# A change to a kernel

A Trainium2 kernel in raw Bass. Each change is traced through the code before it is run; then its result is given, and at the end why.

## The inputs

From the reference program:

~~~python
D_MODEL = 2048
BATCH = 1
SEQ = 256
DEPTH = 1
DEC_BATCH = 1
DEC_SEQ = 32
PAST_LEN = 128
CHUNK = 64
D_CONV = 1024
CONV_WIDTH = 31
N_HEADS = 16
N_KV_HEADS = 4
HEAD_DIM = 64
GROUP = N_HEADS // N_KV_HEADS
D_ATTN = N_HEADS * HEAD_DIM
KV_DIM = N_KV_HEADS * HEAD_DIM
D_MIX = D_CONV + D_ATTN
IN_COLS = 2 * D_CONV + D_ATTN + 2 * KV_DIM
ROT_DIM = HEAD_DIM // 4
ROPE_THETA = 500000.0
WINDOW = 128
WINDOW_CHUNKS = WINDOW // CHUNK
N_MEM = 256
MEM_HEADS = 4
MEM_HEAD_DIM = 128
D_MEM = MEM_HEADS * MEM_HEAD_DIM
PEER_HEADS = 8
N_KEYS = 128
N_EXPERTS = N_KEYS * N_KEYS
PEER_DK = 256
PEER_TOPK = 16
PEER_BLOCK = 256
EPS = 1e-6
NEG = -1e30
kernel_name = "hymba_conformer_swa_peer_stream_step"
~~~

The reference program's inputs, by name, type and shape:

~~~text
x_prompt: float32 [1, 256, 2048]
x_sample: float32 [1, 32, 2048]
mem_prompt: float32 [1, 256, 2048]
cache_conv: float32 [1, 1, 30, 1024]
cache_swa_k: float32 [1, 1, 128, 4, 64]
cache_swa_v: float32 [1, 1, 128, 4, 64]
cache_mem_k: float32 [1, 1, 256, 4, 128]
cache_mem_v: float32 [1, 1, 256, 4, 128]
norm_mix_g: float32 [1, 2048]
w_in: float32 [1, 2048, 3584]
conv_dw_w: float32 [1, 31, 1024]
conv_dw_b: float32 [1, 1024]
conv_ln_g: float32 [1, 1024]
conv_ln_b: float32 [1, 1024]
swa_sinks: float32 [1, 16]
w_out: float32 [1, 2048, 2048]
norm_cross_g: float32 [1, 2048]
norm_mem_g: float32 [1, 2048]
w_cq: float32 [1, 2048, 512]
w_ck: float32 [1, 2048, 512]
w_cv: float32 [1, 2048, 512]
w_co: float32 [1, 512, 2048]
norm_ffn_g: float32 [1, 2048]
peer_wq: float32 [1, 2048, 2048]
peer_subkeys: float32 [1, 8, 2, 128, 128]
peer_u: float32 [1, 16384, 2048]
peer_v: float32 [1, 16384, 2048]
norm_final_g: float32 [2048]
~~~

## The kernel

This version passes the check below. Parts that the changes do not touch are left out, as marked.

~~~python
from contextlib import ExitStack, contextmanager
import concourse.bass as bass
import numpy as np
from concourse import mybir
F32 = mybir.dt.float32
F32R = mybir.dt.float32r
U32 = mybir.dt.uint32
ALU = mybir.AluOpType
ACT = mybir.ActivationFunctionType
AX = mybir.AxisListType
ds = bass.ds
P = 128
D = 2048
DT = D // P
NP_, NS = 256, 32
N = NP_ + NS
MEM = 256
# ... lines 18 to 37 left out
RAW = 4
# ... lines 39 to 58 left out
SAMPLE_UNIT, SAMPLE_PAIR = 16, 8
PAIR_ORDER = (0, 1, 4, 2, 5, 3, 6, 7, 8)
PICKS = 32
DC = D // 512
PQ_PARTS = {3: (0, 0), 4: (0, 1), 5: (1, 0), 6: (1, 1), 8: (2, 0), 9: (2, 1), 10: (3, 0), 11: (3, 1), 14: (8, 0)}
PQ_TOP, PQ_EXP, PQ_GATES = {6: 0, 11: 1}, {7: 0, 12: 1}, {7: 0, 12: 1}
PQ_PACK = {9: 0, 14: 1}
PQ_SUMS = {12: 8, 13: 8}
PARTS = {4: (8, 1), 5: (9, 0), 7: (9, 1), 12: (4, 0), 15: (4, 1), 17: (5, 0), 20: (5, 1), 29: (10, 0), 32: (10, 1), 35: (11, 0),
         37: (11, 1), 44: (6, 0), 47: (6, 1), 49: (7, 0), 52: (7, 1), 63: (12, 0), 65: (12, 1), 68: (13, 0), 71: (13, 1),
         79: (14, 0), 81: (14, 1), 84: (15, 0), 87: (15, 1), 101: (16, 0), 105: (16, 1), 109: (17, 0), 113: (17, 1)}
TOP = {7: 4, 20: 2, 37: 5, 52: 3, 71: 6, 87: 7, 113: 8}
EXP = {n + 1: p for n, p in TOP.items()}
GATES = {n + 2: p for n, p in TOP.items()}
PACK = {24: 2, 56: 3}
SUM_UNITS = ((1, 1), (1, 2), (1, 3), (0, 1), (1, 4), (1, 5), (0, 2), (0, 3), (1, 6), (1, 7), (0, 4), (0, 5), (0, 6), (0, 7))
SUMS = {0: 16, 1: 16, 11: 16, 23: 8, 24: 4, 25: 8, 27: 8, 28: 4, 41: 16, 43: 16, 55: 4, 56: 8, 57: 4, 59: 8, 60: 4, 61: 4,
        73: 8, 74: 4, 75: 8, 76: 4, 77: 8, 89: 4, 91: 8, 93: 4, 95: 8, 97: 4, 99: 4}
WIDE_SUMS = 3
DOT_SLOTS = list(range(10, 71, 4)) + [78, 82, 86, 90] + list(range(92, 116, 2))
A_DOTS = {n: g for g, n in enumerate(DOT_SLOTS)}
A_GELUS = {24: 0, 40: 1, 56: 2, 72: 3, 92: 4, 100: 5, 108: 6, 116: 7}
A_CHUNK = 4
WRITES = ((1, 0), (1, 1), (1, 2), (1, 3), (0, 0), (0, 1), (1, 4), (1, 5), (0, 2), (0, 3), (1, 6), (1, 7), (0, 4), (0, 5), (0, 6), (0, 7))
# ... lines 83 to 89 stand in the diff
V_ADDS = {V_GELU + 1 + 13 * n // 8: n for n in range(PICKS)}
BLK = 8
NBLK = 128 // BLK
C_ID, C_ONE, C_IOTA, C_ROT, C_COS, C_SIN, C_TOK = 0, 128, 256, 384, 512, 800, 1088
C_W = 1091
Q_GMIX, Q_GCROSS, Q_GMEM, Q_GFFN, Q_GFIN, Q_CW, Q_CB, Q_LG, Q_LB, Q_SINK = 0, 16, 32, 48, 64, 80, 328, 336, 344, 352
Q_W = 364
def own_ring(g):
    return g % 2 if g < K16 else (g - K16) % 3
def ring_users(g):
    return [k for k in range(g + 1) if own_ring(k) == own_ring(g)]
class Own:
    def __init__(self, eng, sem):
        self.eng, self.sem, self.n, self.it = eng, sem, 0, 0
    def done(self, ins, by=1):
        ins.then_inc(self.sem, by)
        self.n += by
    def wait(self, back=0):
        self.eng.wait_ge(self.sem, self.it + self.n - back)
    @contextmanager
    def loop(self, i, start, end, per):
        n0 = self.n
        self.it = (i - start) * per
        yield
        assert self.n - n0 == per, (self.n - n0, per)
        self.n, self.it = n0 + per * (end - start), 0
# ... lines 116 to 130 left out
def build(nc, dr):
    swa = swa_units()
    ctx = ExitStack()
    with ctx:
        def sb(where, name, shape, dt=F32):
            return where.enter_context(nc.sbuf_tensor(name, shape, dt))
        def sem(name):
            return ctx.enter_context(nc.semaphore(name))
# ... lines 139 to 142 left out
        hT = sb(ctx, "hT", [P, DT, N])
# ... lines 144 to 153 left out
        wl = sb(ctx, "wl", [P, RAW, DT, P], F32R)
        with ExitStack() as o:
            memsq, memT = sb(o, "memsq", [P, DT, MEM]), sb(o, "memT", [P, DT, MEM])
        wh = sb(ctx, "wh", [P, RAW, DT, P], F32R)
        root = sb(ctx, "root", [P, N])
# ... lines 159 to 161 left out
        sqsum = sb(ctx, "sqsum", [P, N])
        sqt = sb(ctx, "sqt", [P, N])
# ... lines 164 to 207 left out
                ring = sb(o, "ring", [P, 2, D])
# ... lines 209 to 217 left out
                ring_a0 = sb(o, "ring_a0", [P, D])
# ... lines 219 to 225 left out
            same = sb(u, "same", [P, 2, HEADS, K16])
# ... lines 227 to 254 left out
        with v:
# ... lines 256 to 258 left out
            ah = sb(v, "ah", [P, 2, BLK, NP_], F32R)
            sb(v, "over_hbg", [P, 64])
            al = sb(v, "al", [P, 2, BLK, NP_], F32R)
        acc = ctx.enter_context(nc.psum_tensor("acc", [P, 4, 512], F32))
        mis = ctx.enter_context(nc.psum_tensor("mis", [P, 4, 512], F32))
# ... lines 264 to 267 left out
        banks = [[tile[:, c, :] for c in range(DC)] for tile in (acc, mis)]
        spare = hT[:].rearrange("p a n -> p (a n)")
        part3, sres = spare[0:NS, 0:D], spare[0:NS, D:2 * D]
        ssq, sroot, srstd, stmp = sqt[:, 0:16], sqt[:, 16:20], sqt[:, 20:24], sqt[:, 24:28]
        def bcast(ap, n, axis):
            return ap.unsqueeze(axis).broadcast_to(list(ap.shape[:axis]) + [n] + list(ap.shape[axis:]))
        const_in, par_in = sem("const_in"), sem("par_in")
        mem_in = [sem(f"mem_in{n}") for n in range(4)]
        x_in = [sem(f"x_in{n}") for n in range(4)]
        xg_ready = sem("xg_ready")
        mem_sq, mem_ready, mem_stat = sem("mem_sq"), sem("mem_ready"), sem("mem_stat")
        raw_in = [sem(f"raw_in{n}") for n in range(RAW)]
        hi_done, lo_done, slot_used = sem("hi_done"), sem("lo_done"), sem("slot_used")
        acc_free = sem("acc_free")
        split_hi, split_lo = sem("split_hi"), sem("split_lo")
        sq_done, sq_used = sem("sq_done"), sem("sq_used")
        stat_done, root_done, rstd_done = sem("stat_done"), sem("root_done"), sem("rstd_done")
        pool_own, dve_own = sem("pool_own"), sem("dve_own")
        gate_done, sig_done, sgr_done = sem("gate_done"), sem("sig_done"), sem("sgr_done")
        hist_in, cache_in, conv_dve = sem("hist_in"), sem("cache_in"), sem("conv_dve")
        hist_zero, eps_ready, early_out, top_ready = sem("hist_zero"), sem("eps_ready"), sem("early_out"), sem("top_ready")
        vt_done, vt_out = sem("vt_done"), sem("vt_out")
        rot_done, rope_done = sem("rot_done"), sem("rope_done")
        ln_stat, ln_mean, ln_sq, ln_var, ln_root, ln_scaled, silu_done = (
            sem("ln_stat"), sem("ln_mean"), sem("ln_sq"), sem("ln_var"), sem("ln_root"), sem("ln_scaled"), sem("silu_done"))
        sinks_ready, ln_added, ln_used = sem("sinks_ready"), sem("ln_added"), sem("ln_used")
        def att_sems(tag):
            names = ("score", "negmax", "prob", "norm", "turned", "turnout", "value", "valhi", "vallo")
# ... lines 296 to 301 stand in the diff
        pick_in = [sem("pick_in0"), sem("pick_in1")]
        dot_done, sgelu_done, sact_ready, vsum_done = sem("dot_done"), sem("sgelu_done"), sem("sact_ready"), sem("vsum_done")
        hst_turned, hst_copied, hst_out, hst_in = sem("hst_turned"), sem("hst_copied"), sem("hst_out"), sem("hst_in")
        res_turned, part_in, part_sum = sem("res_turned"), sem("part_in"), sem("part_sum")
        routed, exp_done = sem("routed"), sem("exp_done")
        zeroed, zero_out, cells_ready = sem("zeroed"), sem("zero_out"), sem("cells_ready")
        xn_ready, xn_free, sums_ready = sem("xn_ready"), sem("xn_free"), sem("sums_ready")
        xs4_ready, own_ready, packed_in = sem("xs4_ready"), sem("own_ready"), sem("packed_in")
        pick_a_in = [sem("pick_a_in0"), sem("pick_a_in1"), sem("pick_a_in2")]
        dot_a_done, gelu_a_done, h_a_out = sem("dot_a_done"), sem("gelu_a_done"), sem("h_a_out")
        scattered = [sem("scattered0"), sem("scattered1")]
        half_out, gelu_done, h_out = sem("half_out"), sem("gelu_done"), sem("h_out")
        hg_in, prod_done, ah_done, act_ready = sem("hg_in"), sem("prod_done"), sem("ah_done"), sem("act_ready")
        pv_done, fin_in = sem("pv_done"), sem("fin_in")
        fin_sq, fin_sum, fin_root, y_ready, ys_ready = sem("fin_sq"), sem("fin_sum"), sem("fin_root"), sem("y_ready"), sem("ys_ready")
        ys_out = sem("ys_out")
        out_done = sem("out_done")
        def slot_no(base, i, s, stride=4):
            return base + stride * i + s
        def mem_step(part):
            return part // 2 if part < 2 * MEM_TWICE else part - MEM_TWICE
        def swa_scores(k, un):
            lo, t0, g = un["lo"], un["t0"], un["g"]
            rows = slice(lo, lo + HD)
# ... lines 326 to 337 left out
        def swa_result(un):
            rows, t = slice(un["lo"], un["lo"] + HD), 8 + un["t0"]
            src = mis[rows, 3, 0:4 * un["nq"]].rearrange("p (t q) -> p t q", t=4)
            at = (rows, slice(t, t + 4), slice(un["q0"], un["q0"] + un["nq"]))
# ... lines 342 to 349 left out
        def _(sp):
            sp.dma_start(par[:], dr["par"]).then_inc(par_in, 16)
            for n in range(4):
                sp.dma_start(hT[:, 4 * n:4 * n + 4, :], dr["xT"][:, 4 * n:4 * n + 4, :]).then_inc(x_in[n], 16)
# ... lines 354 to 359 left out
            def stream(name, base, start, n_iters):
                with sp.Fori(start, n_iters) as i:
                    for s in range(4):
                        sp.wait_ge(slot_used, slot_no(base, i, s) - RAW + 1)
                        sp.dma_start(raw[:, s], dr[name][4 * i + s]).then_inc(raw_in[s], 16)
            stream("w_mix", GLU0, 1, 5)
            sp.wait_ge(slot_used, VKQ0)
# ... lines 367 to 371 left out
            for b in range(NBLK):
                if b % 4 == 0:
                    sp.wait_ge(slot_used, MEM0 + b // 4 + 1)
# ... lines 375 to 390 left out
            for n in range(120, 128):
                sp.wait_ge(slot_used, U0 + n - RAW + 1)
# ... lines 393 to 406 left out
            def v_iteration(i, last):
                for s in range(16):
                    b = 2 * i + s // 8
                    sp.wait_ge(slot_used, slot_no(V0, i, s, 16) - RAW + 1)
                    sp.dma_start(raw[:, s % 4], dr["v"][16 * i + s]).then_inc(raw_in[s % 4], 16)
                    if last and s >= 8:
                        continue
# ... lines 414 to 425 left out
            sp.wait_ge(slot_used, V0)
            sp.dma_start(gfb[:], dr["gfin"]).then_inc(fin_in, 16)
            v_iteration(NBLK // 2 - 1, True)
            for n, t in enumerate((1, 0)):
                for c in range(DC):
                    sp.wait_ge(y_ready, DC * n + c + 1)
                    sp.dma_start(dr["yp"][t, :, 512 * c:512 * c + 512], yout[:, t, 512 * c:512 * c + 512]).then_inc(out_done, 16)
            sp.wait_ge(early_out, 16 * 7)
            sp.wait_ge(out_done, 16 * 2 * DC)
            sp.wait_ge(ys_out, 16)
        @block.scalar
        def _(act):
            def hi_next(base, i, s, stride=4):
                n = s + AHEAD
                act.wait_ge(raw_in[n % 4], 16 * (base // 4 + (stride // 4) * i + n // 4 + 1))
                act.activation(wh[:, n % 4], raw[:, n % 4], ACT.Copy).then_inc(hi_done, 1)
# ... lines 442 to 445 left out
            def norm_root(n, src, which, count, cols=N):
# ... lines 447 to 449 left out
                act.activation(root[:, 0:cols], src[:, 0:cols], ACT.Sqrt, bias=eps[:, 0:1], scale=1.0 / D).then_inc(root_done, 1)
            act.wait_ge(par_in, 16)
            for t in range(DT):
                if t % 4 == 0:
                    act.wait_ge(x_in[t // 4], 16)
                if t == 4:
                    act.wait_ge(raw_in[0], 16)
                    act.activation(wh[:, 0], raw[:, 0], ACT.Copy).then_inc(hi_done, 1)
                split(xh[:, t, :], hT[:, t, :], par[:, Q_GMIX + t:Q_GMIX + t + 1])
            act.wait_ge(raw_in[1], 16)
            act.activation(wh[:, 1], raw[:, 1], ACT.Copy).then_inc(hi_done, 1)
            def glu_iteration(i, first=False, last=False):
                for s in range(4):
                    if not (last and s >= 4 - AHEAD):
                        hi_next(GLU0, i, s)
                    if last:
                        for t in range(4 * s, 4 * s + 4):
                            act.activation(xg[:, t, :], hT[:, t, :], ACT.Copy, scale=par[:, Q_GMIX + t:Q_GMIX + t + 1]).then_inc(xg_ready, 1)
# ... lines 468 to 476 left out
            glu_iteration(3, last=True)
            act.wait_ge(lo_done, VKQ0)
            act.sem_inc(hi_done, OUT0 - VKQ0)
            for n in range(4):
                at = slice(4 * n, 4 * n + 4)
                act.wait_ge(mem_in[n], 16)
                act.activation(memsq[:, at, :], memT[:, at, :], ACT.Square).then_inc(mem_sq, 1)
# ... lines 484 to 492 left out
            def attention(A, hooks):
                S, units, n = A["sems"], A["units"], len(A["units"])
                for k in range(n + 4):
                    if k in hooks:
                        hooks[k]()
                    if 0 <= k - 3 < n:
# ... lines 499 to 502 left out
                        R = un["rows"]
                        for m, (a, ln, _) in enumerate(un["pieces"]):
                            last = act.activation(probT[0:ln, 2 * m:2 * m + un["subs"], 0:R],
                                                  mis[0:ln, 2, 256 * m:256 * m + P * un["subs"]].rearrange("p (j r) -> p j r", r=P)[:, :, 0:R], ACT.Copy)
                        last.then_inc(S["turnout"], 1)
# ... lines 508 to 511 left out
                    if k < n:
                        un, r = units[k], k % 2
                        R = un["rows"]
# ... lines 515 to 517 left out
                        for j in range(un["subs"]):
                            last = act.activation(prob[0:R, k % 3, 256 * j:256 * j + un["nk"]], mis[0:R, r, 256 * j:256 * j + un["nk"]], ACT.Exp,
                                                  bias=small[0:R, r, 2 + j:3 + j], scale=A["scale"], accum_out=small[0:R, r, 6 + j:7 + j])
                        if A is SWA:
                            last = act.activation(small[:, r, 8:8 + un["subs"]], small[:, r, 4:4 + un["subs"]], ACT.Exp)
                        last.then_inc(S["prob"], 1)
            def ln_squares():
                act.wait_ge(ln_mean, 2)
                for c in range(4):
                    if c >= 2:
                        act.wait_ge(ln_used, c - 1)
                    act.activation(sqb[:, c % 2], y[:, 2 * c:2 * c + 2, :], ACT.Square).then_inc(ln_sq, 1)
            def ln_rootf():
                act.wait_ge(ln_var, 1)
                act.activation(root[:], acc[:, 1, 0:N], ACT.Sqrt, bias=eps[:, 0:1], scale=1.0 / CONV).then_inc(ln_root, 1)
# ... lines 533 to 552 left out
            act.wait_ge(slot_used, OUT0)
            act.wait_ge(early_out, 16 * 7)
            with act.Fori(0, 4) as i:
                for s in range(4):
                    hi_next(OUT0, i, s)
                    act.wait_ge(acc_free, slot_no(OUT0, i, s) + 5)
                    split(one(bh[:, ds(4 * i + s, 1), :]), one(hT[:, ds(4 * i + s, 1), :]), par[:, ds(Q_GCROSS + 4 * i + s, 1)])
            def cross_exp(h):
# ... lines 561 to 564 left out
                for t, (rows, src) in enumerate(((P, mis[:, 0, 0:MEM]), (P, mis[:, 0, MEM:2 * MEM]), (NS, sample_bank(h)[0:NS, 0:MEM]))):
                    last = act.activation(cprob[0:rows, r, MEM * t:MEM * t + MEM], src, ACT.Exp, bias=small[0:rows, r, 3 + t:4 + t],
                                          scale=P ** -0.5, accum_out=small[0:rows, r, 6 + t:7 + t])
                last.then_inc(cr["prob"], 1)
# ... lines 569 to 572 left out
                act.activation(probT[:].rearrange("p a b -> p (a b)"), mis[:, 2, :], ACT.Copy)
                act.activation(probS[:].rearrange("p a b -> p (a b)"), sample_bank(h)[:, MEM:MEM + 2 * NS], ACT.Copy).then_inc(cr["turnout"], 1)
            def cross_hi(h):
                act.wait_ge(cr["value"], h + 1)
                act.activation(ch[:, h, :], mis[:, 3, 0:N], ACT.Copy).then_inc(cr["valhi"], 1)
            hi_next(CQ0, 0, 0)
            norm_root(2, mis[:, 3], stat_done, 1)
            hi_next(CQ0, 0, 1)
            cross_exp(0)
            hi_next(CQ0, 0, 2)
            cross_turnout(0)
            cross_exp(1)
            cross_hi(0)
            hi_next(CQ0, 0, 3)
            cross_turnout(1)
            cross_exp(2)
            cross_hi(1)
            hi_next(CO0, 0, 0)
            cross_turnout(2)
            cross_hi(2)
            cross_exp(3)
            hi_next(CO0, 0, 1)
            cross_turnout(3)
            cross_hi(3)
# ... lines 597 to 602 stand in the diff
                for s in range(4):
                    if first and s == 0:
                        hi_next(PQ0, 0, 0)
                        hi_next(PQ0, 0, 1)
                        norm_root(3, mis[:, 2], stat_done, 2)
                    elif not (first and s == 1):
                        hi_next(PQ0, i, s)
                    if i == 3 and s == 3:
                        normal_hi()
                    if s > 0:
                        pq_scores(i, s - 1)
                    elif i > 0:
                        pq_scores(i - 1, 3)
                    if 4 * i + s in PQ_EXP:
                        softmax_exp(PQ_EXP[4 * i + s])
                    if 4 * i + s in PQ_PACK:
                        pack_rows(PQ_PACK[4 * i + s])
            def normal_hi():
                for j in range(DT):
                    if j % 4 == 0:
                        act.wait_ge(xn_ready, j // 4 + 1)
                        if j < 12:
                            act.wait_ge(xn_free, j // 4 + 1)
                        else:
                            act.wait_ge(slot_used, U0)
                    split(xuh[:, j, :], xn[:, j, 0:NU], par[:, Q_GFFN + j:Q_GFFN + j + 1])
            def pq_scores(i, s):
                act.wait_ge(pq_score, 4 * i + s + 1)
                h = 2 * i + s // 2
                rows = slice(NS * (h % 4), NS * (h % 4) + NS)
# ... lines 633 to 660 left out
            def half_evac(q):
                act.wait_ge(slot_used, U0 + 2 * q + 2)
# ... lines 663 to 678 left out
            def gelu_a(c):
                at = slice(A_CHUNK * c, A_CHUNK * c + A_CHUNK)
# ... lines 681 to 708 left out
            def act_hi(b, r):
                act.wait_ge(prod_done, b + 1)
                act.activation(ah[:, r], gin[:], ACT.Copy).then_inc(ah_done, 1)
# ... lines 712 to 715 left out
            def v_iteration(i, last, hook=None):
                for s in range(16):
                    if not (last and s >= 16 - AHEAD):
                        hi_next(V0, i, s, 16)
                    if s % 8 == 4 and not (last and s > 8):
                        act.wait_ge(h_out, 16 * 32)
                        act_hi(2 * i + s // 8 + 1, (s // 8 + 1) % 2)
                    if hook:
                        hook(s)
            def pick_gelu(s):
                if s == V_GELU % 16:
                    act.wait_ge(dot_done, PICKS)
                    act.activation(hs[:, 1, :], hs[:, 0, :], ACT.Gelu).then_inc(sgelu_done, 1)
            with act.Fori(0, V_GELU // 16) as i:
                v_iteration(i, False)
            v_iteration(V_GELU // 16, False, hook=pick_gelu)
            with act.Fori(V_GELU // 16 + 1, NBLK // 2 - 1) as i:
                v_iteration(i, False)
            v_iteration(NBLK // 2 - 1, True)
            def final_root(n, rows):
                act.activation(sroot[0:rows, n:n + 1], ssq[0:rows, 12 + n:13 + n], ACT.Sqrt, bias=eps[0:rows, 0:1],
                               scale=1.0 / D).then_inc(fin_root, 1)
            act.wait_ge(part_sum, 5)
# ... lines 739 to 746 stand in the diff
                final_root(t, P)
        @block.vector
        def _(dve):
            own = Own(dve, dve_own)
            def lo_next(base, i, s, stride=4):
                n = s + AHEAD
                dve.wait_ge(hi_done, slot_no(base, i, s, stride) + AHEAD + 1)
                dve.tensor_tensor(wl[:, n % 4], raw[:, n % 4], wh[:, n % 4].bitcast(F32), ALU.subtract).then_inc(lo_done, 1)
            def slot_ready(base, i, s, stride=4):
                dve.wait_ge(slot_used, slot_no(base, i, s, stride) + 1)
            def split(dst, src, gain, hi, count):
                dve.wait_ge(split_hi, count)
                dve.scalar_tensor_tensor(dst, src, gain, hi.bitcast(F32), ALU.mult, ALU.subtract).then_inc(split_lo, 1)
            def one(ap):
                return ap.rearrange("p a n -> p (a n)")
            def norm_recip(n, src, cols=N):
                r, t = rstd[:, RSTD[n], 0:cols], root[:, 0:cols]
                dve.wait_ge(root_done, n + 1)
                own.done(dve.reciprocal(r, t))
                own.wait(0)
                own.done(dve.tensor_scalar(t, src[:, 0:cols], 1.0 / D, EPS, ALU.mult, ALU.add))
                for _ in range(2):
                    own.wait(0)
                    own.done(dve.tensor_tensor(t, t, r, ALU.mult))
                own.wait(0)
                own.done(dve.tensor_scalar(t, t, -0.5, 1.5, ALU.mult, ALU.add))
# ... lines 773 to 779 left out
            for t in range(DT):
                if t == 4:
                    dve.wait_ge(hi_done, 1)
                    dve.tensor_tensor(wl[:, 0], raw[:, 0], wh[:, 0].bitcast(F32), ALU.subtract).then_inc(lo_done, 1)
                split(xl[:, t, :], hT[:, t, :], par[:, Q_GMIX + t:Q_GMIX + t + 1], xh[:, t, :], t + 1)
            dve.wait_ge(hi_done, 2)
            dve.tensor_tensor(wl[:, 1], raw[:, 1], wh[:, 1].bitcast(F32), ALU.subtract).then_inc(lo_done, 1)
            def conv(ct, first, n0, n1):
                for n in range(n0, n1):
                    a = n % 2
                    if n == 31:
                        own.wait(0)
                        dve.tensor_tensor(one(y[:, ds(ct, 1), 0:NP_]), cacc[:, 0, 0:NP_], cacc[:, 1, 0:NP_], ALU.add)
                        dve.tensor_tensor(one(y[:, ds(ct, 1), NP_:N]), cacc[:, 0, S0:YW], cacc[:, 1, S0:YW], ALU.add).then_inc(conv_dve, 1)
                        continue
# ... lines 795 to 800 left out
                    if n == 0:
                        own.done(dve.tensor_scalar(cacc[:, 0, :], x, w, par[:, ds(Q_CB + ct, 1)], ALU.mult, ALU.add))
                    elif n == 1:
                        own.done(dve.tensor_scalar(cacc[:, 1, :], x, w, None, ALU.mult))
                    else:
                        own.done(dve.scalar_tensor_tensor(cacc[:, a, :], x, w, cacc[:, a, :], ALU.mult, ALU.add))
            def glu_iteration(i, with_conv, first=False, last=False):
                for s in range(4):
                    if not (last and s >= 4 - AHEAD):
# ... lines 810 to 832 left out
            for i in (2, 3):
                dve.wait_ge(acc_free, GLU0 + 4 + 4 * i)
                glu_iteration(i, True, last=i == 3)
# ... lines 836 to 855 left out
            def rope(n):
                j = ROPE[n]
                bank = mis[:, n % 2, :] if n < ROPE_EARLY else acc[:, 0, :]
                ops = [bank[:, 0:N], sin, cos, sqt[:]]
# ... lines 860 to 867 left out
                for x, other, sn, cs, tmp in parts:
                    ins = dve.tensor_tensor(x, x, tmp, ALU.add)
# ... lines 870 to 872 left out
            def attention(A, hooks):
                S, units, n = A["sems"], A["units"], len(A["units"])
                for k in range(n + 4):
# ... lines 876 to 881 left out
                    if k < n:
# ... lines 883 to 891 left out
                        if A is SWA:
# ... lines 893 to 895 left out
                            dve.tensor_tensor(small[:, r, 4:4 + m], small[:, r, 2:2 + m], sinks[:, c:c + m], ALU.add).then_inc(S["negmax"], 1)
                        else:
                            dve.tensor_scalar(small[0:R, r, 2:2 + m], small[0:R, r, 0:m], -A["scale"], None, ALU.mult).then_inc(S["negmax"], 1)
                    if 0 <= k - 1 < n:
# ... lines 900 to 903 left out
                        if A is SWA:
                            own.done(dve.tensor_tensor(tot, tot, small[0:R, r, 8:8 + m], ALU.add))
# ... lines 906 to 908 left out
                        for j in range(m):
                            p = prob[0:R, (k - 1) % 3, 256 * j:256 * j + un["nk"]]
                            last = dve.tensor_scalar(p, p, small[0:R, r, 10 + j:11 + j], None, ALU.mult)
                        last.then_inc(S["norm"], 1)
            def ln_center():
                dve.wait_ge(ln_stat, 1)
                dve.tensor_scalar(sqt[:], acc[:, 0, 0:N], 1.0 / CONV, None, ALU.mult).then_inc(ln_mean, 1)
                dve.wait_ge(ln_mean, 1)
                dve.tensor_tensor(y[:], y[:], bcast(sqt[:], CT, 1), ALU.subtract).then_inc(ln_mean, 1)
            def ln_scale():
                dve.wait_ge(ln_root, 1)
                own.done(dve.reciprocal(sqsum[:], root[:]))
                own.wait(0)
                dve.wait_ge(ln_sq, 4)
                dve.tensor_tensor(y[:], y[:], bcast(sqsum[:], CT, 1), ALU.mult).then_inc(ln_scaled, 1)
# ... lines 924 to 946 left out
            with dve.Fori(0, 4) as i:
                for s in range(4):
                    lo_next(OUT0, i, s)
                    slot_ready(OUT0, i, s)
                    t = one(hT[:, ds(4 * i + s, 1), :])
                    dve.tensor_tensor(t, t, acc[:, s, 0:N], ALU.add).then_inc(acc_free, 1)
# ... lines 953 to 967 left out
            def cross_norm(h):
# ... lines 969 to 972 left out
                for t, rows in enumerate((P, P, NS)):
                    p = cprob[0:rows, r, MEM * t:MEM * t + MEM]
                    last = dve.tensor_scalar(p, p, small[0:rows, r, 9 + t:10 + t], None, ALU.mult)
                last.then_inc(cr["norm"], 1)
# ... lines 977 to 979 left out
            def co_sum(m):
# ... lines 981 to 984 left out
                dve.tensor_tensor(hT[:, m, :], hT[:, m, :], co_bank(m), ALU.add).then_inc(co_free, 1)
            def co_split(m):
                dve.wait_ge(co_free, m + 1)
                split(xl[:, m, :], hT[:, m, :], par[:, Q_GFFN + m:Q_GFFN + m + 1], xh[:, m, :], 2 * DT + CT + m + 1)
# ... lines 989 to 1012 left out
            for m in range(DT):
                co_sum(m)
                if 8 <= m < 12:
                    dve.wait_ge(co_free, m + 1)
# ... lines 1017 to 1044 left out
            def route(un, part):
                S = [stok[:, un, j, :] for j in range(2)]
                if part == 0:
# ... lines 1048 to 1061 left out
                    own.done(dve.tensor_tensor(cand[:], bcast(v12[:, 0, :], K16, 2), bcast(v12[:, 1, :], K16, 1), ALU.add))
# ... lines 1063 to 1081 left out
                own.done(dve.tensor_reduce(gij[:, 1:3, un, :], eqb[:], AX.X, ALU.add))
            def u_evac(q):
# ... lines 1084 to 1088 left out
                dve.tensor_tensor(hbg[:, c:c + 2, :], acc[:, c:c + 2, 0:NU], hsum[:, q % 2], ALU.add).then_inc(acc_free, 2)
            def softmax_top(pair):
                two = slice(2 * pair, 2 * pair + 2)
                own.wait(0)
                dve.tensor_tensor(gij[:, 0, two, :], tv[:, two, :], bcast(tv[:, two, 0], K16, 2), ALU.subtract).then_inc(top_ready, 1)
            def softmax_gates(pair):
                gates = gij[:, 0, 2 * pair:2 * pair + 2, :]
                dve.wait_ge(exp_done, PAIR_ORDER.index(pair) + 1)
                own.done(dve.tensor_reduce(den[:], gates, AX.X, ALU.add))
# ... lines 1098 to 1101 left out
            def sample_picks():
                dve.scalar_tensor_tensor(eidx[:].rearrange("p (a r) -> p a r", a=2), gij[:, 1, SAMPLE_UNIT:UNITS, :], float(NKEYS),
                                         gij[:, 2, SAMPLE_UNIT:UNITS, :], ALU.mult, ALU.add).then_inc(eidx_ready, 1)
                own.wait(0)
                own.done(dve.tensor_copy(gsp[:].rearrange("p (a r) -> p a r", a=2), gij[:, 0, SAMPLE_UNIT:UNITS, :]))
            def head_cells(pair):
                t, h = 1 - pair // 4, 2 * (pair % 4)
                i_, j_ = (gij[:, n, 2 * pair:2 * pair + 2, :] for n in (1, 2))
                own.done(dve.scalar_tensor_tensor(expert[:, t, h:h + 2], i_, float(NKEYS), j_, ALU.mult, ALU.add))
                own.done(dve.tensor_copy(blk[:], j_))
                own.done(dve.tensor_scalar(cellf[:], i_, float(BLK * NP_), cst[:, C_TOK + t:C_TOK + t + 1], ALU.mult, ALU.add))
# ... lines 1113 to 1115 left out
                own.done(dve.scalar_tensor_tensor(cellf[:], j_, float(NP_), cellf[:], ALU.mult, ALU.add))
                own.wait(0)
                dve.scalar_tensor_tensor(cell[:, t, h:h + 2], blk[:], float((P - 1) * BLK * NP_), cellf[:], ALU.mult, ALU.add).then_inc(cells_ready, 1)
                if t == 1:
                    own.done(dve.tensor_copy(own_rows[:, 0, h:h + 2], expert[:, t, h:h + 2]))
                    own.wait(0)
                    dve.tensor_scalar(own_rows[:, 1, h:h + 2], expert[:, t, h:h + 2], float(NA), cst[:, C_TOK + 2:C_TOK + 3],
                                      ALU.mult, ALU.add).then_inc(own_ready, 1)
# ... lines 1124 to 1132 left out
            def wide_sum(m):
# ... lines 1134 to 1146 left out
                dve.tensor_reduce(gsum[:, t, h, :], eq, AX.X, ALU.add).then_inc(sums_ready, K16)
            def own_x():
                dve.tensor_tensor(xs[:], xn[:, :, NU:NP_], bcast(par[:, Q_GFFN:Q_GFFN + DT], NA, 2), ALU.mult).then_inc(xs_ready, 1)
            def sample_rows():
                dve.wait_ge(xrow_turned, 1)
                own.done(dve.tensor_tensor(xs[:], hT[:, :, NP_:N], bcast(par[:, Q_GFFN:Q_GFFN + DT], NS, 2), ALU.mult))
                own.wait(0)
                dve.tensor_tensor(xs[:], xs[:], bcast(rstd[:, 1, NP_:N], DT, 1), ALU.mult).then_inc(xs_ready, 1)
            def own_dot(g):
# ... lines 1156 to 1159 left out
                dve.tensor_tensor_reduce(rows[:], rows[:], xrow_a[:], 1.0, 0.0, ALU.mult, ALU.add, hs_a[:, 0, g:g + 1]).then_inc(dot_a_done, 1)
            def pick_dot(g):
# ... lines 1162 to 1164 left out
                dve.tensor_tensor_reduce(ring[:, g % 2, :], ring[:, g % 2, :], xrow[:], 1.0, 0.0, ALU.mult, ALU.add,
# ... lines 1166 to 1173 left out
            def sums(count):
                nonlocal summed
                end = summed + count
                while summed < end:
# ... lines 1178 to 1224 left out
            def act_lo(b, r):
# ... lines 1226 to 1228 left out
                dve.tensor_tensor(al[:, r], gin[:], ah[:, r].bitcast(F32), ALU.subtract).then_inc(act_ready, 1)
            def pick_add(g):
# ... lines 1231 to 1238 left out
                dve.scalar_tensor_tensor(xrow[:], ring[:, g % 2, :], asp[:, g:g + 1], xrow[:], ALU.mult, ALU.add).then_inc(vsum_done, 1)
            def sample_sum(n):
# ... lines 1241 to 1247 left out
                if n < 4:
                    other = (sres, ring[0:NS, 0, :], ring[0:NS, 1, :], part3)[n]
                    dve.tensor_tensor(xrow[0:NS, :], xrow[0:NS, :], other, ALU.add).then_inc(part_sum, 1)
                elif n == 4:
                    dve.tensor_tensor_reduce(ring[0:NS, 0, :], xrow[0:NS, :], xrow[0:NS, :], 1.0, 0.0, ALU.mult, ALU.add,
                                             ssq[0:NS, 14:15]).then_inc(part_sum, 1)
            def final_rstd(n, rows):
                r, t, q = srstd[0:rows, n:n + 1], stmp[0:rows, n:n + 1], ssq[0:rows, 12 + n:13 + n]
                own.done(dve.tensor_scalar(t, q, 1.0 / D, EPS, ALU.mult, ALU.add))
# ... lines 1257 to 1262 left out
                own.done(dve.tensor_scalar(t, t, -0.5, 1.5, ALU.mult, ALU.add))
# ... lines 1264 to 1266 left out
            def v_iteration(i, last):
                for s in range(16):
                    if not (last and s >= 16 - AHEAD):
                        lo_next(V0, i, s, 16)
                    if not (last and s > 8):
# ... lines 1272 to 1280 left out
                    if last and 6 <= s < 11:
# ... lines 1282 to 1296 left out
            for n, t in enumerate((1, 0)):
                dve.wait_ge(fin_sq, DC * n + DC)
                dve.tensor_reduce(ssq[:, 12 + t:13 + t], ssq[:, DC * t:DC * t + DC], AX.X, ALU.add).then_inc(fin_sum, 1)
                dve.wait_ge(fin_sum, n + 1)
                final_rstd(t, P)
                for c in range(DC):
                    at = slice(512 * c, 512 * c + 512)
                    dve.scalar_tensor_tensor(yout[:, t, at], banks[t][c], srstd[:, t:t + 1], gfb[:, at], ALU.mult, ALU.mult).then_inc(y_ready, 1)
        @block.tensor
        def _(pe):
            def product(out, w, mh, ml, n, before=None, freed=None):
                wr, blocks = w
                for j in range(n):
# ... lines 1310 to 1312 left out
                    pe.matmul(out, wh[:, wr, b, :], mh(j), start=(j == 0), stop=False)
                    pe.matmul(out, wh[:, wr, b, :], ml(j), start=False, stop=False)
                    ins = pe.matmul(out, wl[:, wr, b, :], mh(j), start=False, stop=(j == n - 1))
# ... lines 1316 to 1318 left out
            def slot(base, i, s, mh, ml, cols=N, before=None, stride=4, freed=None):
# ... lines 1320 to 1322 left out
                product(acc[:, s % 4, 0:cols], (s % 4, lambda j: j), lambda j: mh[:, j, 0:cols], lambda j: ml[:, j, 0:cols],
                        DT, before, freed).then_inc(slot_used, 1)
            def u_slot(i, s, first=False):
# ... lines 1326 to 1328 left out
                for j in range(DT):
                    if first:
                        pe.wait_ge(split_lo, 3 * DT + CT + j + 1)
                    pe.matmul(acc[:, s, 0:2 * NU], wh[:, s, j, :], xu[:, j, 0:2 * NU], start=(j == 0), stop=False)
                    ins = pe.matmul(acc[:, s, 0:NU], wl[:, s, j, :], xuh[:, j, :], start=False, stop=(j == DT - 1))
                ins.then_inc(slot_used, 1)
# ... lines 1335 to 1349 left out
            for n in range(12):
# ... lines 1351 to 1356 left out
                ins.then_inc(slot_used, 1)
# ... lines 1358 to 1387 left out
            def attention(A, hooks, fill):
                S, units, n = A["sems"], A["units"], len(A["units"])
                for k in range(n + 3):
# ... lines 1391 to 1400 left out
                    if 0 <= k - 2 < n:
                        un, r = units[k - 2], (k - 2) % 3
                        R = un["rows"]
# ... lines 1404 to 1422 left out
            def ln_sum():
                pe.wait_ge(rstd_done, 2)
                pe.wait_ge(ln_added, 1)
                pe.matmul(acc[:, 0, 0:N], ones, sqsum[:], start=True, stop=True).then_inc(ln_stat, 1)
# ... lines 1427 to 1434 left out
            def mem_part(m, part):
# ... lines 1436 to 1442 left out
                if part == 3:
                    ins.then_inc(slot_used, 1)
# ... lines 1445 to 1459 left out
            def total(bank):
                pe.matmul(mis[:, bank, 0:N], ones, sqsum[:], start=True, stop=True).then_inc(stat_done, 1)
# ... lines 1462 to 1483 left out
            def cross_value(h):
# ... lines 1485 to 1487 left out
                cols = slice(P * h, P * h + P)
# ... lines 1489 to 1494 left out
            def co_part(m, heads):
                for h in heads:
                    pe.wait_ge(cr["vallo"], h + 1)
                    w, out = (m // 4, 4 * (m % 4) + h), co_bank(m)
                    pe.matmul(out, wh[:, w[0], w[1], :], ch[:, h, :], start=(h == 0), stop=False)
                    pe.matmul(out, wh[:, w[0], w[1], :], cl[:, h, :], start=False, stop=False)
                    ins = pe.matmul(out, wl[:, w[0], w[1], :], ch[:, h, :], start=False, stop=(h == MH - 1))
                if heads[-1] == MH - 1:
                    ins.then_inc(co_done if m % 4 < 3 else slot_used, 1)
# ... lines 1504 to 1547 left out
            for m in range(6, DT):
                if m % 4 == 0:
                    pe.wait_ge(lo_done, CO0 + m // 4 + 1)
                if m >= 8:
                    pe.wait_ge(co_free, m - 7)
# ... lines 1553 to 1568 left out
            def scores(i, s, first):
# ... lines 1570 to 1576 left out
                rows = slice(NS * (h % 4), NS * (h % 4) + NS)
# ... lines 1578 to 1601 left out
            for s in range(4):
                u_slot(HST_IT, s)
                if s == TURN_S:
                    pe.wait_ge(xrow_out, 8)
                    for c in range(DT):
                        ins = pe.transpose(mis[0:NS, c // 4, P * (c % 4):P * (c % 4) + P], hT[:, c, NP_:N], ident)
                    ins.then_inc(hst_turned, 1)
            for s in range(4):
                u_slot(31, s)
            def residual():
                pe.wait_ge(hst_copied, 4)
                for t in (1, 0):
                    for d in range(DT):
                        if t == 0 and d % 4 == 0:
                            pe.wait_ge(acc_free, V0 + 1 + d // 4)
                        ins = pe.matmul(banks[t][d // 4][:, P * (d % 4):P * (d % 4) + P], hT[:, d, P * t:P * t + P], ident,
                                        start=(d % 4 == 0), stop=False, is_transpose=True)
                ins.then_inc(res_turned, 1)
            residual()
            def v_iteration(i, last=False):
                for s in range(16):
                    g = slot_no(V0, i, s, 16)
                    r, j = s // 8, s % 8
# ... lines 1625 to 1640 stand in the diff
            v_iteration(NBLK // 2 - 1, last=True)
        @block.gpsimd
        def _(pool):
            own = Own(pool, pool_own)
            def one(ap):
                return ap.rearrange("p a n -> p (a n)")
            pool.wait_ge(par_in, 16)
            pool.memset(glu[:, :, 0:HIST], 0.0).then_inc(hist_zero, 1)
            for n in range(8):
                if n % 2 == 0:
                    pool.wait_ge(x_in[n // 2], 16)
                if n >= 2:
                    pool.wait_ge(sq_used, n - 1)
                src = hT[:, 2 * n:2 * n + 2, :]
                pool.tensor_tensor(sqb[:, n % 2], src, src, ALU.mult).then_inc(sq_done, 1)
            pool.dma_start(glu[:, :, S0:S0 + HIST], dr["cconv"]).then_inc(hist_in, 16)
            with pool.Fori(0, 4) as i:
                for s in range(2):
                    n = 2 * i + s
                    pool.wait_ge(sig_done, n + 1)
                    pool.wait_ge(acc_free, GLU0 + 4 + 2 * n)
                    if s == 0:
                        pool.wait_ge(rstd_done, 1)
# ... lines 1664 to 1669 left out
            for t in range(1, CT - 1):
# ... lines 1671 to 1673 left out
                own.done(pool.tensor_tensor(sqsum[:], y[:, 0, :] if t == 1 else sqsum[:], y[:, t, :], ALU.add))
            pool.wait_ge(slot_used, MEM0)
# ... lines 1676 to 1680 left out
            pool.tensor_tensor(sqsum[:], sqsum[:], y[:, CT - 1, :], ALU.add).then_inc(ln_added, 1)
# ... lines 1682 to 1687 left out
            for c in range(1, 4):
                pool.wait_ge(ln_sq, c + 1)
                if c == 1:
                    own.done(pool.tensor_tensor(sqacc[:], sqb[:, 0], sqb[:, 1], ALU.add))
                    own.wait(0)
                    pool.sem_inc(ln_used, 2)
                else:
                    own.wait(0)
                    own.done(pool.tensor_tensor(sqacc[:], sqacc[:], sqb[:, c % 2], ALU.add))
            own.wait(0)
            pool.sem_inc(ln_added, 1)
            pool.wait_ge(ln_var, 1)
            pool.dma_start(smkT[:], dr["smkT"]).then_inc(smem_in, 16)
            pool.dma_start(smv[:], dr["smv"]).then_inc(smem_in, 16)
            pool.wait_ge(acc_free, OUT0 + 4)
            pool.dma_start(dr["mkvT"], mkvT[:]).then_inc(early_out, 16)
            pool.wait_ge(ln_scaled, 1)
            own.done(pool.memset(sqsum[:], 0.0))
            with pool.Fori(0, 4) as i, own.loop(i, 0, 4, 8):
                for s in range(4):
                    t = one(hT[:, ds(4 * i + s, 1), :])
                    pool.wait_ge(acc_free, slot_no(OUT0, i, s) + 5)
                    own.wait(0)
                    own.done(pool.tensor_tensor(sqt[:], t, t, ALU.mult))
                    own.wait(0)
                    own.done(pool.tensor_tensor(sqsum[:], sqsum[:], sqt[:], ALU.add))
            own.wait(0)
            pool.sem_inc(sq_done, 1)
            pool.wait_ge(stat_done, 1)
            own.done(pool.memset(sqsum[:], 0.0))
# ... lines 1718 to 1729 stand in the diff
            for a in range(4):
                pool.tensor_tensor(xn[:, 4 * a:4 * a + 4, :], hT[:, 4 * a:4 * a + 4, 0:NP_], bcast(rstd[:, 1, 0:NP_], 4, 1), ALU.mult).then_inc(xn_ready, 1)
            def pick(g):
                k = g % PICKS
                if g >= 2 and g < PICKS + 2:
                    pool.wait_ge(dot_done, g - 1)
                if g >= PICKS + 2:
                    pool.wait_ge(vsum_done, k - 1)
                pool.indirect_dma_start(ring[:, g % 2, :], None, dr["ur" if g < PICKS else "vr"],
                                        bass.IndirectOffsetOnAxis(ap=eidx[:, k:k + 1], axis=0)).then_inc(pick_in[g % 2], 16)
            def own_pick(g):
                a, r = g // K16, g % K16
                if g == 0:
                    pool.wait_ge(pq_score, 16)
                    pool.wait_ge(xrow_turned, 1)
                if r == 0:
                    pool.wait_ge(packed_in, 16 * GROUP * (a + 1))
                before = ring_users(g)[:-1]
                if before:
                    pool.wait_ge(dot_a_done, before[-1] + 1)
                pool.indirect_dma_start(ring_a[own_ring(g)][:], None, dr["ur"],
                                        bass.IndirectOffsetOnAxis(ap=packed[:, 0, a, r:r + 1], axis=0)).then_inc(pick_a_in[own_ring(g)], 16)
            own_cells = dr["ha"].rearrange("p j n -> (p j n)").unsqueeze(1)
            def own_hidden(c):
                pool.wait_ge(gelu_a_done, c + 1)
                if c:
                    pool.wait_ge(h_a_out, 16 * A_CHUNK * c)
                for g in range(A_CHUNK * c, A_CHUNK * c + A_CHUNK):
                    a, r = g // K16, g % K16
                    pool.indirect_dma_start(own_cells, bass.IndirectOffsetOnAxis(ap=packed[:, 1, a, r:r + 1], axis=0), hs_a[:, 1, g:g + 1],
                                            None).then_inc(h_a_out, 16)
            cells_of = dr["G"].rearrange("b p j n -> (b p j n)").unsqueeze(1)
            def write_cells(t, h):
                pair = 4 * (1 - t) + h // 2
                pool.wait_ge(cells_ready, PAIR_ORDER.index(pair) + 1)
                if h:
                    pool.wait_ge(scattered[t], 16 * K16 * h)
                for r in range(K16):
                    for g in A_PICKS.get((t, h), {}).get(r, ()):
                        own_pick(g)
                    to = bass.IndirectOffsetOnAxis(ap=cell[:, t, h, r:r + 1], axis=0)
                    if (t, h) in SUM_UNITS:
                        if r % 4 == 0:
                            pool.wait_ge(sums_ready, K16 * SUM_UNITS.index((t, h)) + r + 4)
                        pool.indirect_dma_start(cells_of, to, gsum[:, t, h, r:r + 1], None).then_inc(scattered[t], 16)
                    else:
                        pool.indirect_dma_start(cells_of, to, gij[:, 0, 2 * pair + h % 2, r:r + 1], None).then_inc(scattered[t], 16)
            pool.wait_ge(zero_out, 16 * (NBLK + 1))
            for t, h in WRITES:
                write_cells(t, h)
                if (t, h) in A_CELLS:
                    own_hidden(A_CELLS[t, h])
            own_pick(28)
            own_pick(29)
            own_hidden(6)
            own_pick(30)
            own_pick(31)
            own_hidden(7)
            pool.wait_ge(eidx_ready, 1)
            pool.wait_ge(routed, 1)
            pick(0)
            pick(1)
            for k in range(2, 2 * PICKS):
                if k == 3:
                    pool.wait_ge(hst_out, 16)
                    pool.wait_ge(res_turned, 1)
                    pool.dma_start(sres, dr["hst"]).then_inc(hst_in, 16)
                pick(k)
            pool.wait_ge(vsum_done, PICKS)
            for q, to in ((1, ring[0:NS, 0, :]), (2, ring[0:NS, 1, :]), (3, part3)):
                pool.dma_start(to, xrow[NS * q:NS * q + NS, :]).then_inc(part_in, 16)
            pool.wait_ge(ys_ready, 1)
            pool.dma_start(dr["ys"], xrow[0:NS, :]).then_inc(ys_out, 16)
def slots(w):
    k, m = w.shape
    return np.ascontiguousarray(w.reshape(k // P, P, m // P, P).transpose(2, 1, 0, 3))
def tiles(x):
    n, d = x.shape
    return np.ascontiguousarray(x.reshape(n, d // P, P).transpose(2, 1, 0))
# ... lines 1809 to 1846 left out
    order = [HD * h + d for t in range(8) for h in (8 * (t // 4) + t % 4, 8 * (t // 4) + t % 4 + 4) for d in range(HD)]
# ... lines 1848 to 1896 left out
~~~

## The check

Each version is built for the chip and then run in the instruction-level simulator with its race detector on. The run must end, and the outputs must be finite and agree with the reference within bounds. A version can fail by a data race, a semaphore race, a deadlock, NaN or inf, wrong values, a read of memory that it has not written, or a refusal by the build. The simulator fills memory that was never written with NaN and refuses most reads of bytes that still belong to an earlier tile.

## Change 1, to the kernel above

~~~diff
--- before.py
+++ after.py
@@ -83,7 +83,7 @@
 A_PICKS = {(1, 2): {0: (0, 1)}, (1, 3): {14: (2,)}, (0, 0): {10: (3,)}, (0, 1): {6: (4,)}, (1, 4): {0: (5,), 11: (6,)},
            (1, 5): {3: (7,), 15: (8,)}, (0, 2): {0: (9,), 5: (10,)}, (0, 3): {0: (11,), 9: (12,)}, (1, 6): {0: (13,), 11: (14,)},
            (1, 7): {3: (15,), 15: (16,)}, (0, 4): {0: (17, 18)}, (0, 5): {0: (19,), 10: (20,)},
-           (0, 6): {0: (21,), 4: (22,), 9: (23,), 14: (24,)}, (0, 7): {0: (25,), 5: (26,), 11: (27,)}}
+           (0, 6): {0: (21,), 4: (22,), 9: (23,), 14: (24,)}, (0, 7): {0: (25,), 5: (26,), 9: (27,), 14: (28,)}}
 A_CELLS = {(1, 4): 0, (0, 2): 1, (1, 6): 2, (0, 4): 3, (0, 6): 4, (0, 7): 5}
 V_DOTS = {2 * n: n for n in range(PICKS)}
 V_GELU = 2 * PICKS
@@ -296,6 +296,7 @@
             return {n: sem(f"{tag}_{n}") for n in names}
         sw, cr = att_sems("swa"), att_sems("cross")
         co_done, co_free = sem("co_done"), sem("co_free")
+        co_sq, co_sq_used = sem("co_sq"), sem("co_sq_used")
         smem_in, sk_in = sem("smem_in"), sem("sk_in")
         pq_score, pq_out = sem("pq_score"), sem("pq_out")
         eidx_ready, xs_ready, xrow_turned, xrow_out = sem("eidx_ready"), sem("xs_ready"), sem("xrow_turned"), sem("xrow_out")
@@ -597,6 +598,9 @@
             for m in range(DT):
                 act.wait_ge(co_free, m + 1)
                 split(xh[:, m, :], hT[:, m, :], par[:, Q_GFFN + m:Q_GFFN + m + 1])
+                if m >= 2:
+                    act.wait_ge(co_sq_used, m - 1)
+                act.activation((sqt, root)[m % 2][:], hT[:, m, :], ACT.Square).then_inc(co_sq, 1)
                 if m in CO_NEXT:
                     hi_next(CO0, 0, CO_NEXT[m])
             def pq(i, first):
@@ -739,8 +743,8 @@
             final_root(2, NS)
             act.wait_ge(slot_used, V0)
             for n, t in enumerate((1, 0)):
-                act.wait_ge(pv_done, n + 1)
                 for c in range(DC):
+                    act.wait_ge(pv_done, DC * n + c + 1)
                     act.activation(yout[:, t, 512 * c:512 * c + 512], banks[t][c], ACT.Square,
                                    accum_out=ssq[:, DC * t + c:DC * t + c + 1]).then_inc(fin_sq, 1)
                 act.wait_ge(fin_sum, n + 1)
@@ -1625,16 +1629,23 @@
                     if j == 0:
                         pe.wait_ge(act_ready, 2 * i + r + 1)
                     pe.wait_ge(lo_done, g + 1)
-                    end = last and s == 15
+                    if last and s == 15:
+                        for t in (1, 0):
+                            tok = slice(P * t, P * t + P)
+                            for c in range(DC):
+                                wt = slice(4 * c, 4 * c + 4)
+                                pe.matmul(banks[t][c], ah[:, r, j, tok], wh[:, s % 4, wt, :].rearrange("p a n -> p (a n)"), start=False, stop=False)
+                                pe.matmul(banks[t][c], al[:, r, j, tok], wh[:, s % 4, wt, :].rearrange("p a n -> p (a n)"), start=False, stop=False)
+                                pe.matmul(banks[t][c], ah[:, r, j, tok], wl[:, s % 4, wt, :].rearrange("p a n -> p (a n)"),
+                                          start=False, stop=True).then_inc(pv_done, 1)
+                        continue
                     for t in (1, 0):
                         tok = slice(P * t, P * t + P)
-                        for ap, w, stop in ((ah, wh, False), (al, wh, False), (ah, wl, end)):
+                        for ap, w in ((ah, wh), (al, wh), (ah, wl)):
                             for c in range(DC):
                                 ins = pe.matmul(banks[t][c], ap[:, r, j, tok], w[:, s % 4, 4 * c:4 * c + 4, :].rearrange("p a n -> p (a n)"),
-                                                start=False, stop=stop)
-                        if end and t == 1:
-                            ins.then_inc(pv_done, 1)
-                    ins.then_inc(pv_done if end else slot_used, 1)
+                                                start=False, stop=False)
+                    ins.then_inc(slot_used, 1)
             v_iteration(0)
             with pe.Fori(1, NBLK // 2 - 1) as i:
                 v_iteration(i)
@@ -1718,12 +1729,13 @@
             pool.wait_ge(slot_used, CO0)
             pool.dma_start(skT[:], dr["skT"]).then_inc(sk_in, 16)
             for m in range(DT):
-                pool.wait_ge(co_free, m + 1)
-                own.wait(0)
-                own.done(pool.tensor_tensor(sqt[:], hT[:, m, :], hT[:, m, :], ALU.mult))
-                own.wait(0)
-                own.done(pool.tensor_tensor(sqsum[:], sqsum[:], sqt[:], ALU.add))
-            own.wait(0)
+                pool.wait_ge(co_sq, m + 1)
+                if m == 0:
+                    own.wait(0)
+                else:
+                    pool.wait_ge(co_sq_used, m)
+                pool.tensor_tensor(sqsum[:], sqsum[:], (sqt, root)[m % 2][:], ALU.add).then_inc(co_sq_used, 1)
+            pool.wait_ge(co_sq_used, DT)
             pool.sem_inc(sq_done, 1)
             pool.wait_ge(slot_used, PQ0)
             pool.wait_ge(rstd_done, 4)
~~~

### Trace

1. The diff in order.
 - `A_PICKS[(0, 7)]`: pick 27 moves from r=11 to r=9, and pick 28 is added at r=14. It touches `ring_a[...]`, `pick_a_in[...]` and the Pool queue.
 - New semaphores `co_sq`, `co_sq_used`.
 - ScalarE now squares `hT[:, m, :]` into `sqt` or `root` alternately and increments `co_sq`.
 - ScalarE final phase waits on `pv_done` per bank, `DC * n + c + 1`.
 - TensorE's last slot is reordered bank by bank, one `pv_done` increment each, eight in all.
 - Pool drops its multiply and only adds the squares into `sqsum`, counting `co_sq_used`.

2. Square buffers: can ScalarE overwrite one that Pool still reads? For m=0 and 1 there is no wait. For m=2 (`sqt`) the wait is `co_sq_used >= 1`, which is Pool's add of m=0. For m=3 (`root`) it is 2, the add of m=1. For m=15 it is 14, the add of m=13. Each reuse waits for the reader two steps back. Pool waits `co_sq >= m + 1` before its add. ScalarE can be at most two squares ahead, in the other buffer. Closed.

3. The `sqsum` chain: at m=0 Pool runs `own.wait(0)`, which covers `own.done(pool.memset(sqsum[:], 0.0))`. At m=1 it waits `co_sq_used >= 1`, at m=15 it waits 15, and after the loop 16 (`DT`), then `sem_inc(sq_done, 1)`. Every read-after-write on `sqsum` has a completion wait. `own.n` falls on Pool, but its waits use the running count, so nothing is stranded.

4. Prior users of the two buffers: `root` was last written by `norm_root(2, ...)` and read on VectorE by `norm_recip`, whose steps wait on `dve_own`. ScalarE's first write of `root`, at m=1, follows `co_free >= 2`, an increment from a later VectorE `co_sum`. `sqt` was Pool's scratch in the OUT0 loop, where the adds end in `own.wait(0)` and `sq_done`, then `stat_done` leads to `norm_root(2)`. The next write of `root`, `norm_root(3, mis[:, 2], stat_done, 2)`, needs the total that follows `sq_done`, hence all 16 adds. No conflict appears in the printed lines; VectorE lines in the cross part are left out.

5. The operands of the square: float32 SBUF to float32 SBUF, `[P, N]` with N=288, legal on ScalarE; the Pool add has only SBUF operands. `hT[:, m, :]` is final once `co_free` reaches m+1, since `co_sum` increments it on its write.

6. Final banks: the last slot goes t=1, c=0..3, then t=0, c=0..3, so `pv_done` reads 1..4 when the `mis` banks are complete and 5..8 for `acc`. ScalarE loops n=0 with t=1, waiting 1, 2, 3, 4; then n=1 with t=0, waiting 5..8. Does TensorE writing bank c+1 collide with a read of bank c? These are different PSUM banks, and the Trainium skill's page "PSUM — Partial Sum Buffer" makes a collision a matter of the same bank and quadrant. The increment is attached to the last of the three matmuls on that bank, and matmuls complete in order. The three terms ah·wh, al·wh and ah·wl are all kept. `slot_used` was not incremented at the last slot before either.

7. The pick table: `write_cells(0, 7)` is the last of `WRITES`. At r=0 it issues pick 25, at r=5 pick 26, at r=9 pick 27, at r=14 pick 28. After the loop the Pool code is `own_pick(28)`, `own_pick(29)`, `own_hidden(6)`, `own_pick(30)`, `own_pick(31)`, `own_hidden(7)`. Does some hunk remove the first of these? The last hunk begins at old line 1718 and ends at the `rstd_done` wait; no hunk reaches this place. So pick 28 is issued twice.

8. Is the second issue held back? `own_ring(28)` is (28-16)%3 = 0. `ring_users(28)` is 0, 2, ..., 14 and 16, 19, 22, 25, 28, thirteen entries; `before[-1]` is 25, so both issues wait `dot_a_done >= 26`. The first issue already passed that wait, so the second passes at once. Between them stand only the scatters for r=14 and r=15 of (0, 7), and `pool.wait_ge(sums_ready, ...)` runs only at r%4 == 0. No wait on `pick_a_in[0]` or on `dot_a_done >= 29` separates them.

9. Consequence: two indirect DMAs write all of `ring_a[0]` with no order between them. The page "DMA: Bandwidth & Descriptors" states that two DMAs through one queue are not ordered and that only a completion wait orders them. The DMAs carry the same rows, but the writes are still unordered. `own_dot(28)` also works in place: `tensor_tensor_reduce(rows[:], rows[:], xrow_a[:], ...)` reads and writes that buffer. Its own wait is in left-out lines; any count that the first load can meet leaves the second load racing with the read and the product write.

10. Counting onward: `pick_a_in[0]` should stand at 13*16 = 208 after pick 28 and 224 after pick 31. With the duplicate it reaches 224 before pick 31 and 240 after it. If the left-out wait of `own_dot(31)` is the ring count 224, it can pass with pick 31 not yet landed. Pick 31 itself waits `dot_a_done >= 29`, that is, dot 28, and not the second load of pick 28. So its DMA is also unordered against the duplicate on Pool's side. The shared semaphore counted by two in-flight DMAs is a semaphore hazard as well, and stale values could follow.

11. Move of pick 27 alone: ring (27-16)%3 = 2, previous user 24, wait `dot_a_done >= 25`. Issued at r=9 rather than r=11, it only waits earlier. Do dots up to 24 depend on later cells? Pick 24 was issued at (0, 6), r=14, and its dot needs only that load and the VectorE schedule, so no new cycle is visible. Pick 28's first issue needs dot 25, whose pick was issued at r=0 of the same unit; the same holds.

12. Weighing: the squares and the bank-by-bank ending hold up. The duplicate `own_pick(28)` gives two unordered writes of `ring_a[0]` on any schedule, independent of hidden lines. The semaphore ambiguity and a stale dot 31 come with it but need the consumer's wait. The forecast is a failure by data race, with a semaphore race as the nearest alternative.

Verdict before the run: it fails with a data race (chance of passing: 4 in 100).

### Result

The version failed with a data race.

~~~text
RaceCondition: Single-core race (core 0)
WRITE(ring_a0) without proper synchronization with prior op WRITE(ring_a0) that updates pick_a_in0 to 208, but this WRITE only waited on pick_a_in0 >= 192. Both are SDMA packets (numbered per (queue, engine) ring, over the whole run, in the order their producers registered them): prior is packets on SWDGE queue 0 (qPoolDynamic) engines 0,1,2,3,4,5,6,7,8,9,10,11,12,13,14,15 (#315 on engine 0); current is packets on SWDGE queue 0 (qPoolDynamic) engines 0,1,2,3,4,5,6,7,8,9,10,11,12,13,14,15 (#322 on engine 0): same ring (engine 0), but no packet from #315 up to (not including) #322 carries DMB or [cut]
Prior Instruction I-12773 :  PL DMACopy out=[dt.float32@ring_a0_set:[[2048, 128], [1, 2048]]] in=[dt.float32@in_ur_set:[[2048, 16384], [1, 2048]], dt.uint32@packed_set+28:[[64, 128], [1, 1]], R[Pool_last_index_12771]] queue=qPoolDynamic mode=Copy oob_is_err=True cce_op=AluOpType.bypass single_packet=False ant_dge_precooked=False  update:S[pick_a_in0]+=16
Current Instruction I-12797 :  PL DMACopy out=[dt.float32@ring_a0_set:[[2048, 128], [1, 2048]]] in=[dt.float32@in_ur_set:[[2048, 16384], [1, 2048]], dt.uint32@packed_set+28:[[64, 128], [1, 1]], R[Pool_last_index_12795]] queue=qPoolDynamic mode=Copy oob_is_err=True cce_op=AluOpType.bypass single_packet=False ant_dge_precooked=False  update:S[pick_a_in0]+=16
~~~

## Trying a fix

Steps 7 to 9 found it: `own_pick(28)` is issued at r=14 of (0, 7) and again after the `WRITES` loop. The message's two writes of `ring_a0` are these, both reading `packed_set+28`; the prior raises `pick_a_in0` to 208, while the current waited only on 192. The trailing call must go.

~~~diff
--- before.py
+++ after.py
@@ -1792,5 +1792,4 @@
                 if (t, h) in A_CELLS:
                     own_hidden(A_CELLS[t, h])
-            own_pick(28)
             own_pick(29)
             own_hidden(6)
~~~

Pick 28 is then issued once, at r=14, and `pick_a_in[0]` ends at 13*16 = 208 after it and 224 after pick 31, as before the change. Picks 29, 30 and 31 keep their order and waits. The remaining risk is the values that come of the alternating squares in `sqt` and `root`, since the outputs were not compared, and, hidden by the first race, the eight `pv_done` steps. Both look closed in the printed lines. Chance of passing: 84 in 100.

The patched version passed the check.

The run confirms that the duplicate load was the fault this check stopped on; the patched version was not run on a chip. The patch cures it and gives up nothing of the change: picks 27 and 28 stay at r=9 and r=14, and no other index is issued twice in the printed lines. No run tested the squares or the `pv_done` order alone. No statement in the try needs correcting.

## Why change 1 failed

The message and a skill page give the rule: a later DMA's write is not ordered after an earlier DMA's write, even on one queue, without a wait that follows the earlier one's completion. Both issues of pick 28 wait for the dot of pick 25, and neither waits for the other load. In the kernel before the change the table stopped at 27 in `(0, 7)`, so the tail call was the only load.

A chip could be harmed (not run). The two loads carry the same rows, but pick 31 also writes ring 0 and waits only for dot 28, which the first load can satisfy. A late duplicate could overwrite pick 31's rows, and its increments could stand in for pick 31's.

The trace in hindsight. The forecast of the trace was right. Steps 7 to 9 decided it, and step 10's 208 is the count in the message.

Step 8, "Between them stand only the scatters for r=14 and r=15", is false. `A_CELLS` has `(0, 7): 5`, so `own_hidden(5)` follows, with waits `gelu_a_done >= 6` and `h_a_out >= 320` and four more scatters. Neither wait names the first load of pick 28.

Step 4, "`root` was last written by `norm_root(2, ...)`", is false. `norm_recip` then writes it through `t`.

Step 4 also rested on left-out cross lines, and steps 9 and 10 on the unseen waits of `own_dot`. The second hazard, in step 10, goes with the duplicate. The patched version keeps the squares, the bank order and the moved picks, and its pass settles those doubts for the simulator.

To carry over. When a table entry moves a DMA issue into a loop, list every place that issues that index and check that the old explicit call is gone; a wait for the buffer's previous user does not order a second load of the same index.
